# A change to a kernel

A Trainium2 kernel in Tile. Each change is traced through the code before it is run; then its result is given, and at the end why.

## The inputs

From the reference program:

~~~python
D_MODEL = 1024
BATCH = 1
SEQ = 512
DEPTH = 2
GRID_W = 64
CTX_LEN = 256
EPS = 1e-6
CONV_W = 3
W_GROUP = D_MODEL // 4
MIX_WIDTH = 4 * W_GROUP
S5_CH = 16
S5_GROUPS = W_GROUP // S5_CH
S5_STATE = 64
HY_ORDER = 2
HY_BANDS = 16
HY_EMB = 1 + 2 * HY_BANDS
HY_HIDDEN = 64
HY_TARGET = 1e-2
HY_FAST_PCT = 0.3
HY_SLOW_PCT = 1.5
RET_HEADS = 4
RET_DK = W_GROUP // RET_HEADS
RET_DV = W_GROUP // RET_HEADS
RET_CHUNK = 128
RET_ROPE_BASE = 10000.0
RET_DECAY_MIN_EXP = 5.0
RET_DECAY_MAX_EXP = 12.0
MLA_HEADS = 4
MLA_NOPE = 64
MLA_ROPE = 32
MLA_V = W_GROUP // MLA_HEADS
MLA_Q_RANK = 192
MLA_KV_RANK = 128
MLA_QK = MLA_NOPE + MLA_ROPE
Q_BLOCK = 128
ROPE_BASE = 10000.0
D_FF = 2816
OFF_HY = W_GROUP
OFF_RET = OFF_HY + 3 * W_GROUP
OFF_MLA = OFF_RET + 4 * W_GROUP
IN_WIDTH = OFF_MLA + MLA_Q_RANK + MLA_KV_RANK + MLA_ROPE
kernel_name = 'hybrid_parallel_heads_dit_block'
~~~

The reference program's inputs, by name, type and shape:

~~~text
x: float32 [1, 512, 1024]
c: float32 [1, 1024]
ctx: float32 [1, 256, 1024]
c_ctx: float32 [1024]
ada_w: float32 [2, 1024, 6144]
ada_b: float32 [2, 6144]
norm_g: float32 [2, 4, 1024]
w_in: float32 [2, 1024, 2400]
w_out: float32 [2, 1024, 1024]
s5_lam_re: float32 [2, 2, 16, 64]
s5_lam_im: float32 [2, 2, 16, 64]
s5_log_dt: float32 [2, 2, 16]
s5_b_re: float32 [2, 2, 16, 64, 16]
s5_b_im: float32 [2, 2, 16, 64, 16]
s5_c_re: float32 [2, 2, 16, 16, 64]
s5_c_im: float32 [2, 2, 16, 16, 64]
s5_d: float32 [2, 256]
s5_glu_w: float32 [2, 256, 256]
s5_glu_b: float32 [2, 256]
hy_conv_w: float32 [2, 3, 768]
hy_conv_b: float32 [2, 768]
hy_w1: float32 [2, 33, 64]
hy_b1: float32 [2, 64]
hy_w2: float32 [2, 64, 64]
hy_b2: float32 [2, 64]
hy_w3: float32 [2, 64, 1024]
hy_freq: float32 [2, 64]
hy_deltas: float32 [2, 1024]
hy_bias: float32 [2, 2, 256]
ret_decay_exp: float32 [2, 2, 4]
ret_gn_g: float32 [2, 256]
mla_q_norm_g: float32 [2, 192]
mla_kv_norm_g: float32 [2, 128]
mla_w_uq: float32 [2, 192, 384]
mla_w_ukv: float32 [2, 128, 512]
ffn_w_up: float32 [2, 1024, 5632]
ffn_conv_w: float32 [2, 3, 5632]
ffn_conv_b: float32 [2, 5632]
ffn_w_down: float32 [2, 2816, 1024]
~~~

## The kernel

This version passes the check below. Parts that the changes do not touch are left out, as marked.

~~~python
import math
from contextlib import ExitStack, contextmanager
import numpy as np
import concourse.bass as bass
import concourse.tile as tile
from concourse import mybir
from concourse._compat import with_exitstack
F32 = mybir.dt.float32
F32R = mybir.dt.float32r
I32 = mybir.dt.int32
AF = mybir.ActivationFunctionType
ALU = mybir.AluOpType
AX = mybir.AxisListType
PSUM = bass.MemoryType.PSUM
DRAM = bass.MemoryType.DRAM
L = 2
D = 1024
NC, NL = 256, 512
NT = NC + NL
KD = D // 128
DFF = 2816
NFF = DFF // 128
EPS = 1e-6
NCH = NT // 8
MAGIC = 12582912.0
TWO_PI = 6.283185
# ... lines 27 to 29 left out
FFG = [4, 2, 4, 4, 4, 4]
WPRIO = 300
W_ADA, W_H, W_A, W_A2, W_B = 1, 5, (2, 2), (1, 1), (2, 2)
W_PREP, W_SPEC, ORDER = 5, 3, ("rs", "sr")
JOBS = ("grmh", "hrmg")
REUSE = "pool"
QUEUES = "ssssassssp"
W_START = "xaxapxsapasapasaaa"
TLS = False
W_FF = 1
N_OPEN = (3, 3)
NMM = 4
def _c(a):
    return np.ascontiguousarray(a, dtype=np.float32)
def _dft_tables(n):
    n2 = 2 * n
    R = n2 // 128
# ... lines 47 to 83 left out
def _consts():
# ... lines 85 to 96 left out
    for n, nm in ((NL, "l"), (NC, "c")):
# ... lines 98 to 110 left out
    col = np.tile(np.arange(64), NL // 64).astype(f)
# ... lines 112 to 120 left out
def _pt(v):
    v = np.asarray(v)
    n = v.shape[-1] // 128
    return np.moveaxis(v.reshape(v.shape[:-1] + (n, 128)), -1, 0)
def _wtiles(w, nk):
    l, k, n = w.shape
    return _c(w.reshape(l, nk, 128, n // 128, 128).transpose(0, 3, 2, 1, 4))
# ... lines 128 to 138 left out
    kr = np.arange(m0 + 320, m0 + 352)
# ... lines 140 to 174 left out
    def dup(v):
        v = v.transpose(3, 0, 1, 2)
        return np.concatenate([v, v], 0).reshape(128, L, 32)
    def pair(v):
        v = v.reshape(L, 2, 8, 2, 64).transpose(3, 4, 0, 1, 2)
        return v.reshape(128, L, 16)
# ... lines 181 to 196 left out
FILL, W_T = (8, 17), 1
@with_exitstack
def tile_kernel(ctx, tc, I, out, dbg=None, upto=None):
    nc = tc.nc
    act, dve, pe, pool, sp = nc.scalar, nc.vector, nc.tensor, nc.gpsimd, nc.sync
    qa, qs, qv, qb, qy, qh, qc, qm, qw, qp = [dict(s=sp, a=act, p=pool)[c] for c in QUEUES]
    names = [0]
    def nm(s):
        names[0] += 1
        return f"{s}_{names[0]}"
    def new(p, shape, tag, dt=F32, **kw):
        return p.tile(list(shape), dt, tag=tag, name=nm(tag), **kw)
    def mkpool(name, **kw):
        return tc.tile_pool(name=nm(name), bufs=1, reuse_waits=REUSE, **kw)
    def tap(name, ap, a, b, k=None):
        if dbg is not None and name in dbg:
            d = dbg[name] if k is None else dbg[name][:, k]
            sp.dma_start(d[..., a:b], ap)
    con = ctx.enter_context(tc.tile_pool(name="con", bufs=1))
    dr = ctx.enter_context(tc.tile_pool(name="dr", bufs=1, space=DRAM))
    wp = ctx.enter_context(tc.tile_pool(name="wp", bufs=1))
    hp = ctx.enter_context(tc.tile_pool(name="hp", bufs=1))
    psp = ctx.enter_context(tc.tile_pool(name="psp", bufs=1, space=PSUM))
    def mm_ps():
        return new(psp, [128, 512], "mm", bufs=NMM)
    def sm_ps():
        return new(psp, [128, 512], "sm", bufs=8 - NMM)
    def st_tile(dt=F32):
        return new(wp, [128, NT], "st", dt, bufs=4)
    def cload(name, shape):
        t = new(con, shape, "c_" + name)
        late_loads.append((t, I[name]))
        return t
    late_loads = []
    ident = cload("k_ident", [128, 128])
# ... lines 232 to 239 left out
    ones64 = new(con, [128, 64], "ones64")
# ... lines 241 to 251 left out
    OFF, LEN = (0, NC), (NC, NL)
    SUBS = {0: [(0, 0)], 1: [(1, 0), (1, 256)]}
    def load_raw(src, n=1024):
        raw = new(wp, [128, 1024], "wr", bufs=3)
        qw.dma_start(raw[:, :n], src)
        return raw
    def split_w(raw, hi, lo):
        act.copy(hi, raw)
        dve.tensor_tensor(lo, raw, hi.bitcast(F32), ALU.subtract)
    def load_w(src):
        with tc.high_priority(offset=WPRIO):
            raw = load_raw(src)
            hi = new(wp, [128, 1024], "wh", F32R, bufs=3)
            lo = new(wp, [128, 1024], "wl", F32R, bufs=3)
            split_w(raw, hi, lo)
        return hi, lo
    def blk(w, n=128):
        return lambda k: (w[0][:, k * n:(k + 1) * n], w[1][:, k * n:(k + 1) * n])
    def passes(W, ks):
        n = len(ks)
        for i, k in enumerate(ks):
            wh, wl = W(k)
            yield wh, k, 0, i == 0, False
            yield wh, k, 1, False, False
            yield wl, k, 0, False, i == n - 1
    def dense(W, X, ks, segs, fine=False, outs=None):
# ... lines 278 to 290 left out
        def __init__(self, W, X, ks, segs, room):
            self.a, self.room, self.outs = (W, X, ks), room, {1: mm_ps()}
            self.todo = [x for s in segs for x in SUBS[s]]
        def part(self, s, h):
            W, X, ks = self.a
            if s not in self.outs:
                self.outs[s] = self.room()
            for w, k, j, f, z in passes(W, ks):
                pe.matmul(self.outs[s][:, h:h + 256], w, X(k, s, j)[:, h:h + 256], start=f, stop=z)
            self.todo.remove((s, h))
        def rest(self):
            while self.todo:
                self.part(*self.todo[0])
            return self.outs
    def ctx_room():
        b = []
        def room():
            if not b:
                ps = mm_ps()
                b.extend((ps[:, 256:], ps[:, :256]))
            return b.pop()
        return room
    opened = {}
    def open_jobs(keys, srcs, H, segs):
        room = ctx_room()
        for k, src in zip(keys, srcs):
            opened[k] = Job(blk(load_w(src)), of(H), range(KD), segs(k), room)
        subs = [x for s in (1, 0) for x in SUBS[s]]
        for x in subs[:-1] if any(0 in segs(k) for k in keys) else subs[:1]:
            for k in keys:
                opened[k].part(*x)
                yield
    def product(key, src, H, segs):
        if key in opened:
            return opened.pop(key).rest()
        return dense(blk(load_w(src)), of(H), range(KD), segs)
    def of(H):
        return lambda k, s, j: H[s][j][:, k]
    def split(hi, lo, src):
        act.copy(hi, src)
        dve.tensor_tensor(lo, src, hi.bitcast(F32), ALU.subtract)
    def rsqrt_cols(p, src, n):
        v = new(p, [128, n], "rq_v")
        y = new(p, [128, n], "rq_y")
        a = new(p, [128, n], "rq_a")
        dve.tensor_scalar(v, src, EPS, None, ALU.add)
        dve.tensor_scalar(y.bitcast(I32), v.bitcast(I32), 1, 0x7FFFFFFF, ALU.logical_shift_right, ALU.bitwise_xor)
        dve.tensor_scalar(y, y, 2.0 ** -65.6, None, ALU.mult)
        for _ in range(3):
            dve.tensor_tensor(a, y, y, ALU.mult)
            dve.scalar_tensor_tensor(a, a, -0.5, v, ALU.mult, ALU.mult)
            dve.scalar_tensor_tensor(y, a, 1.5, y, ALU.add, ALU.mult)
        return y
    def rs_rows(p, items, chunks, w=1):
        ps = sm_ps()
        n = len(chunks) * w
        for i, c in enumerate(chunks):
            for j, (ap, rhs) in enumerate(items):
                pe.matmul(ps[:, i * w:(i + 1) * w], ap[:, c * 128:(c + 1) * 128], rhs,
                          start=(j == 0), stop=(j == len(items) - 1))
        return rsqrt_cols(p, ps[:, :n], n)
    def rs_bcast(ps, rs, cols):
        for i, c in enumerate(cols):
            pe.transpose(ps[:, i * 128:(i + 1) * 128], rs[:, c:c + 1].to_broadcast([128, 128]), ident)
    def conv3(u, outs, vw, segs):
        for s in segs:
            ps, o, m = outs[s], OFF[s], LEN[s]
            act.activation(u[:, o:o + m], ps, AF.Identity, bias=vw[:, 3:4], scale=vw[:, 1:2])
            dve.scalar_tensor_tensor(u[:, o + 1:o + m], ps[:, 0:m - 1], vw[:, 0:1], u[:, o + 1:o + m], ALU.mult, ALU.add)
            dve.scalar_tensor_tensor(u[:, o:o + m - 1], ps[:, 1:m], vw[:, 2:3], u[:, o:o + m - 1], ALU.mult, ALU.add)
    def dtile(shape, tag):
        return new(dr, shape, tag)
# ... lines 363 to 374 left out
    def flush_loads():
        for t, src in late_loads:
            sp.dma_start(t, src)
        late_loads.clear()
    def ada_setup():
        c2 = new(con, [128, KD, 32], "ada_c")
        dve.memset(c2, 0.0)
        craw = cload("c", [128, KD, 2])
        flush_loads()
        act.activation(c2[:, :, 0:2], craw, AF.Silu)
        return c2
# ... lines 386 to 388 left out
        ps = sm_ps()
# ... lines 390 to 433 left out
    def sincos(ang, k, out_):
        dve.tensor_scalar(ang[:, 1], ang[:, 0], 0.25, None, ALU.add)
        dve.tensor_scalar(k, ang, MAGIC, MAGIC, ALU.add, ALU.subtract)
        dve.tensor_tensor(ang, ang, k, ALU.subtract)
        act.activation(out_, ang, AF.Sin, scale=TWO_PI)
    def s5_prep(l, p):
# ... lines 440 to 462 left out
        A = [(trig[:, 1, 256 * w:256 * w + 256], trig[:, 0, 256 * w:256 * w + 256]) for w in range(2)]
# ... lines 464 to 490 left out
        for h in range(2):
            for d in (1, 0):
                g = slice(16 * d + 8 * h, 16 * d + 8 * h + 8)
                BC = new(p, [128, 4, 8, 16], "q_BC")
# ... lines 495 to 504 left out
                PB = new(p, [128, 8, 8, 16], "q_PB")
# ... lines 506 to 552 left out
        act.activation(dec, xr, AF.Exp, scale=8.0)
# ... lines 554 to 605 left out
    def hy_spectra(l, p, n, nmx, dst):
        R = 2 * n // 128
# ... lines 608 to 617 left out
        def sine(ps, b, o):
            t = new(p, [64, 2, n], "y_kk")
            a, k = t[:, 0], t[:, 1]
            dve.tensor_scalar(a, ps, b, hs[:, 2:3], ALU.add, ALU.mult)
            dve.tensor_scalar(k, a, INV_2PI, MAGIC, ALU.mult, ALU.add)
            dve.tensor_scalar(k, k, MAGIC, None, ALU.subtract)
            for cw in (CW1, CW2, CW3):
                dve.scalar_tensor_tensor(a, k, -cw, a, ALU.mult, ALU.add)
            dve.tensor_scalar(a, a, 3.141592, -3.141592, ALU.min, ALU.max)
            act.activation(o, a, AF.Sin)
        h1 = new(p, [64, n], "y_win")
        h2 = new(p, [64, n], "y_h2")
        ps = sm_ps()
# ... lines 631 to 633 left out
        ps = sm_ps()
# ... lines 635 to 637 left out
        for o in range(2):
# ... lines 639 to 671 left out
            S = new(p, [128, T2, 256], "y_S")
# ... lines 673 to 677 left out
            for cl in range(R // 2):
# ... lines 679 to 681 left out
                B = lambda i: tb[:, i * 128:(i + 1) * 128]
# ... lines 683 to 704 left out
    def long_conv(p, z, n, nmx, K, o, tg):
        R = 2 * n // 128
        zo = z
        def al(nm_, shape):
            if nm_ == "pl" and tg["ri"] is None:
                return st_tile()[:, :512].rearrange("p (a b) -> p a b", a=2)
            return new(p, shape, tg["u" if nm_ == "pl" else "o"], bufs=2)
        def pair():
            t = new(p, [128, 2, 2, 256], tg["pr"]) if tg["pr"] else \
                new(wp, [128, 1024], "wr", bufs=3).rearrange("p (x a b) -> p x a b", x=2, a=2)
            return t[:, 0], t[:, 1]
        gp = planes(al, z, R)
        Y = []
        def back(cl, B, ri):
            RE, IM = ri[:, 0], ri[:, 1]
            ps = sm_ps()
            f = ((4, RE, 5, IM), (6, RE, 7, IM)) if cl == 0 else ((3, RE, 5, IM), (4, RE, 3, IM))
            for dst, (b0, x0, b1, x1) in zip((ps[:, :256], ps[:, 256:]), f):
                pe.matmul(dst, B(b0), x0, start=True, stop=False)
                pe.matmul(dst, B(b1), x1, start=False, stop=True)
            y = new(p, [128, 2, 256], tg["y"], bufs=tg["ny"])
            act.copy(fl(y), ps)
            Y.append(y)
        pend = None
        for cl in range(R // 2):
            tb = new(wp, [128, 1024], "ar", bufs=3)
            qh.dma_start(tb, I["k_tab" + nmx][cl])
            B = lambda i, tb=tb: tb[:, i * 128:(i + 1) * 128]
# ... lines 733 to 735 left out
            P, Q = pl[:, 0], pl[:, 1]
# ... lines 737 to 756 left out
        if R == 4:
            A, B = Y
# ... lines 759 to 765 left out
        E, O = new(p, [128, 256], tg["o"], bufs=2), new(p, [128, 256], tg["o"], bufs=2)
# ... lines 767 to 783 left out
    def hyena(l, p, put, s, tg):
        n, t0, nmx = LEN[s], OFF[s], "cl"[s]
        K = hy_K[l] if s else hy_Kc
# ... lines 787 to 818 left out
    def s5_in(l, inproj):
        for i in range(2):
            o = inproj(i, (1, 0), True)
            t = st_tile().rearrange("p (j n) -> p j n", j=8)
            tv = t.rearrange("p j n -> p n j")
            act.copy(tv[:, 32:96], o[1].rearrange("p (n j) -> p n j", j=8))
            act.copy(tv[:, 0:32], o[0].rearrange("p (n j) -> p n j", j=8))
            u = s5_u[l][128 * i:128 * i + 128]
            qs.dma_start(u[:, :, 0:96], t)
            qs.dma_start(u[:, :, 96:128], t[:, :, 0:32])
    def s5_run(l, p, put, segs, busy=lambda: False):
# ... lines 830 to 832 left out
        U = new(p, [128, 16, 128], "A_U")
        T = new(p, [128, 16, 128], "A_T")
# ... lines 835 to 838 left out
        def states(qt, d):
            SB = new(p, [128, 4, 128], "A_SB", bufs=2)
            qc.dma_start(fl(SB), s5_SB[l][d][:, 512 * qt:512 * qt + 512])
            CA = new(p, [128, 4, 128], "A_CA", bufs=2)
# ... lines 843 to 855 left out
            GT = new(p, [128, 2, 2, 192], "A_GT", bufs=2)
            HS = new(p, [128, 2, 2, 192], "A_HS", bufs=2)
            G, t, S = GT[:, 0], GT[:, 1], HS[:, 1]
            H = HS[:, 0].rearrange("p r (e n) -> p r e n", e=2)
# ... lines 860 to 875 left out
        def outputs(qt, d, CA, H):
# ... lines 877 to 894 left out
            Y = out_["Y"]
# ... lines 896 to 899 left out
        pend = None
# ... lines 901 to 944 left out
        act.activation(x, e, AF.Exp, scale=-math.log(2.0))
# ... lines 946 to 963 left out
    def ret_rope(t, rr):
        sw = st_tile()[:, :NL]
        for b in range(4):
            act.copy(sw[32 * b:32 * b + 32], t[32 * (b ^ 1):32 * (b ^ 1) + 32, NC:])
        dve.tensor_tensor(sw, sw, rr[:, 1], ALU.mult)
        dve.tensor_tensor(t[:, NC:], t[:, NC:], rr[:, 0], ALU.mult)
        dve.tensor_tensor(t[:, NC:], t[:, NC:], sw, ALU.add)
    def ret(l, p, put, segs):
        full = 0 in segs
        s0 = 0 if full else NC
# ... lines 974 to 998 left out
        for pr in range(2):
# ... lines 1000 to 1092 left out
    def mla(l, p, segs, busy=lambda: False):
        full = 0 in segs
        s0 = 0 if full else NC
        def lent(shape, alt, dt=F32):
            if alt == "st":
                return st_tile(dt)
            if alt in ("wr", "ar"):
                return new(wp, shape, alt, bufs=3)
            return new(p, shape, alt, dt, bufs=2)
        P = []
        for i in (2, 0, 1):
            t = lent([128, NT], "st") if i == 2 else new(p, [128, NT], f"B_P{i}")
            z = s0 if i == 0 else 0
            qm.dma_start(t[:, z:], pd[l][16 + i][:, z:])
            P.append(t)
        P = [P[1], P[2], P[0]]
# ... lines 1109 to 1116 left out
        qm.dma_start(mr, I["k_mrope"])
        sq = lent([128, NT], "B_Q")
        act.activation(sq, kn, AF.Square)
        rk = rs_rows(p, [(sq, ones[:, 2:3])], range(6))
        def scale(t, r, g, rs, c0, z):
            for b in range(z, NT, 512):
                m = min(512, NT - b)
                ps = sm_ps()
                rs_bcast(ps, rs, range(b // 128 - c0, (b + m) // 128 - c0))
                dve.scalar_tensor_tensor(t[:r, b:b + m], t[:r, b:b + m], g, ps[:r, :m], ALU.mult, ALU.mult)
        scale(kn, 128, mlag[:, l, 2:3], rk, 0, 0)
        yield
        sq0, sq1 = lent([128, NT], "B_Q"), lent([64, NT], "B_R")
        act.activation(sq0[:, s0:], P[0][:, s0:], AF.Square)
        act.activation(sq1[:, s0:], P[1][0:64, s0:], AF.Square)
        rq = rs_rows(p, [(sq0, ones[:, 1:2]), (sq1, ones[0:64, 1:2])], range(s0 // 128, 6))
        for i, r in ((0, 128), (1, 64)):
            scale(P[i], r, mlag[:r, l, i:i + 1], rq, s0 // 128, s0)
        yield
        vt = new(p, [128, 6, 4, 64], "B_v")
        for J2 in range(3):
            ps = sm_ps()
            for j in range(2):
                J = 2 * J2 + j
                pe.matmul(ps[:, j * 256:(j + 1) * 256], kn[:, 128 * J:128 * J + 128], wk[:, 256:512], start=True, stop=True)
            act.copy(vt[:, 2 * J2:2 * J2 + 2], ps.rearrange("p (j h e) -> p j h e", j=2, h=4))
        kr = P[1]
        dve.tensor_tensor(kr[64:96, NC:], P[1][64:96, NC:], mr[64:96, 0], ALU.mult)
        t = lent([128, NL], "B_o")
        dve.tensor_tensor(t[64:96], P[1][96:128, NC:], mr[96:128, 1], ALU.mult)
        dve.tensor_tensor(kr[64:96, NC:], kr[64:96, NC:], t[64:96], ALU.add)
        krs = new(p, [128, NT], "B_kr", F32R)
        act.copy(krs[64:96], kr[64:96])
        dve.tensor_tensor(krs[0:32], kr[64:96], krs.bitcast(F32)[64:96], ALU.subtract)
        act.activation(krs[96:97], kr[96:97], AF.Copy, bias=1.0, scale=0.0)
        act.activation(krs[32:33], kr[32:33], AF.Copy, bias=0.0, scale=0.0)
        yield
        def qproj(m, s):
            ps = mm_ps()[:, :LEN[s]]
            c = slice(128 * m, 128 * m + 128)
            cs = slice(OFF[s], OFF[s] + LEN[s])
            pe.matmul(ps, wq[0][:, c], P[0][:, cs], start=True, stop=False)
            pe.matmul(ps, wq[1][:, c], P[1][0:64, cs], start=False, stop=True)
            return ps
        def kproj(pr, s):
            ps = mm_ps()[:, :LEN[s]]
            pe.matmul(ps, wk[:, 128 * pr:128 * pr + 128], kn[:, OFF[s]:OFF[s] + LEN[s]], start=True, stop=True)
            return ps
        while busy():
            yield
        qr = lent([128, NT], "st")
        if full:
            act.copy(qr[:, 0:NC], qproj(2, 0))
        t = lent([128, NL], "B_o")
        dve.tensor_tensor(qr[:, NC:], qproj(2, 1), mr[:, 0], ALU.mult)
        dve.tensor_tensor(t, qproj(3, 1), mr[:, 1], ALU.mult)
        dve.tensor_tensor(qr[:, NC:], qr[:, NC:], t, ALU.add)
        qrh, qrl = lent([128, NT], "st", F32R), lent([128, NT], "st", F32R)
        split(qrh[:, s0:], qrl[:, s0:], qr[:, s0:])
        yield
        return qproj, kproj, vt, krs, qrh, qrl
    def mla_heads(l, p, put, segs, pre):
        qproj, kproj, vt, krs, qrh, qrl = pre
        s0 = 0 if 0 in segs else NC
        sc = 96 ** -0.5
        def hilo(dst, rows, cs, ps, src):
            act.copy(dst[0][rows, cs], ps[src])
            dve.tensor_tensor(dst[1][rows, cs], ps[src], dst[0].bitcast(F32)[rows, cs], ALU.subtract)
        def score(ps, a, b):
            pe.matmul(ps, a[0], b[0], start=True, stop=False)
            pe.matmul(ps, a[0], b[1], start=False, stop=False)
            pe.matmul(ps, a[1], b[0], start=False, stop=True)
        QK = []
        def maxima(pr):
            for h in (2 * pr, 2 * pr + 1):
                Q = [new(p, [97, NT], t, F32R, bufs=2) for t in ("B_Q", "B_R")]
                K = [new(wp, [97, NT], t, F32R, bufs=3) for t in ("wh", "wl")]
                for x, y in zip(Q, (qrh, qrl)):
                    pool.dma_start(x[64:96, s0:], y[32 * h:32 * h + 32, s0:])
                for x, r in zip(K, (64, 0)):
                    pool.dma_start(x[64:97], krs[r:r + 33])
                QK.append((Q, K))
            for s in (1, 0):
                cs = slice(OFF[s], OFF[s] + LEN[s])
                kps = kproj(pr, s)
                for hh in range(2):
                    hilo(QK[2 * pr + hh][1], slice(0, 64), cs, kps, slice(64 * hh, 64 * hh + 64))
                if s in segs:
                    qps = qproj(pr, s)
                    for hh in range(2):
                        hilo(QK[2 * pr + hh][0], slice(0, 64), cs, qps, slice(64 * hh, 64 * hh + 64))
                yield
            for hh in range(2):
                Q, K = QK[2 * pr + hh]
                mx, mf = new(p, [128, 4, 2], "m_mx", bufs=2), new(p, [128, 6], "m_mf", bufs=2)
                for s in segs:
                    n, c0 = LEN[s], OFF[s] // 128
                    for c in range(n // 128):
                        qc = [x[0:96, OFF[s] + c * 128:OFF[s] + c * 128 + 128] for x in Q]
                        for j in ((0,) if s == 0 else (1, 0)):
                            ps = mm_ps()[:, :LEN[j]]
                            score(ps, qc, [x[0:96, OFF[j]:OFF[j] + LEN[j]] for x in K])
                            dve.tensor_reduce(mf[:, c:c + 1] if s == 0 else mx[:, c, j:j + 1], ps, AX.X, ALU.max)
                        if c % 2:
                            yield
                    if s == 1:
                        dve.tensor_reduce(mf[:, 2:6], mx, AX.X, ALU.max)
                yield
                for s in segs:
                    n, c0 = LEN[s], OFF[s] // 128
                    pm = sm_ps()
                    for c in range(n // 128):
                        pe.matmul(pm[0:1, c * 128:(c + 1) * 128], mf[:, c0 + c:c0 + c + 1], ident, start=True, stop=True)
                    cs = slice(OFF[s], OFF[s] + n)
                    act.mul(Q[0][96:97, cs], pm[0:1, :n], -1.0)
                    dve.scalar_tensor_tensor(Q[1][96:97, cs], pm[0:1, :n], -1.0, Q[0].bitcast(F32)[96:97, cs], ALU.mult, ALU.subtract)
                yield
        def attend(pr, s, J, nj, pTs, po, acc):
            n = LEN[s]
            for hh in range(2):
                pe.matmul(po[64 * hh:64 * hh + 64, :n], vt[:, J, 2 * pr + hh], pTs[hh][:, :n], start=(J == 0), stop=(J == nj - 1))
            if J < nj - 1:
                return
            ps = sm_ps()
            for hh in range(2):
                pe.matmul(ps[64 * hh:64 * hh + 64, :n], ones64, acc[hh][:, :n], start=True, stop=True)
            o = new(p, [128, 512], "B_o", bufs=2)
            dve.reciprocal(o[:, :n], ps[:, :n])
            dve.tensor_tensor(o[:, :n], po[:, :n], o[:, :n], ALU.mult)
            put("catm", pr, s, o[:, :n])
        def values(pr):
            pend = []
            for s in segs:
                n = LEN[s]
                cs = slice(OFF[s], OFF[s] + n)
                nj = 6 if s else 2
                po = sm_ps()
                acc = [new(p, [128, 512], "B_a", bufs=2) for _ in range(2)]
                for J in range(nj):
                    pTs = []
                    for hh in range(2):
                        Q, K = QK[2 * pr + hh]
                        ps = mm_ps()[:, :n]
                        score(ps, [x[:, J * 128:J * 128 + 128] for x in K], [x[:, cs] for x in Q])
                        pT = new(p, [128, 512], "B_p", bufs=4)
                        act.activation(pT[:, :n], ps, AF.Exp, scale=sc)
                        pTs.append(pT)
                    if J:
                        for hh in range(2):
                            (pool, dve)[hh].tensor_tensor(acc[hh][:, :n], (acc if J > 1 else old)[hh][:, :n], pTs[hh][:, :n], ALU.add)
                    old = pTs
                    pend.append((pr, s, J, nj, pTs, po, acc))
                    if len(pend) > 1:
                        attend(*pend.pop(0))
                    yield
            while pend:
                attend(*pend.pop(0))
            yield
        for pr in range(2):
            yield from maxima(pr)
            yield from values(pr)
    class Rms:
        def __init__(self, p):
            self.p, self.ps, self.k = p, sm_ps(), 0
        def feed(self, sq):
            for i in range(sq.shape[1]):
                q = 32 * (self.k % 4)
                pe.matmul(self.ps[q:q + 32, :256], ones32, sq[:, i], start=(self.k < 4), stop=(self.k >= KD - 4))
                self.k += 1
        def done(self):
            row = new(con, [128, 256], "n_row", bufs=2)
            act.copy(row, self.ps[:, :256])
            yield
            pc = sm_ps()
            for i in range(2):
                pe.matmul(pc[:, i:i + 1], row[:, i * 128:(i + 1) * 128], ones[:, 0:1], start=True, stop=True)
            rs = rsqrt_cols(self.p, pc[:, :2], 2)
            yield
            ps = sm_ps()
            rs_bcast(ps, rs, range(2))
            return ps[:, :256]
    def norm_sums(p, x, t):
        rms = Rms(p)
        n = t[0].shape[1]
        for i in range(KD // n):
            act.activation(t[i], x[:, n * i:n * i + n], AF.Square)
            rms.feed(t[i])
        return (yield from rms.done())
    def norm_h(x, rb, H, l, which, s, h, t):
        md, der = mods[l]
        r = 1 if s == 0 else 0
        hh, hl = (z[:, :, h:h + 256] for z in H[s])
        for k in range(KD):
            sh, g = md[:, 24 * which + k, r:r + 1], der[:, 2 * which, k, r:r + 1]
            dve.scalar_tensor_tensor(t[:, k], x[:, k], g, rb, ALU.mult, ALU.mult)
            act.activation(hh[:, k], t[:, k], AF.Identity, bias=sh)
            dve.scalar_tensor_tensor(hl[:, k], t[:, k], sh, hh.bitcast(F32)[:, k], ALU.add, ALU.subtract)
    def norm_half(t, H, which, s, h, i):
        md, der = mods[0]
        r = 1 if s == 0 else 0
        q = slice(h, h + 256)
        sh = md[:, 24 * which + 4 * i:24 * which + 4 * i + 4, r]
        g = der[:, 2 * which, 4 * i:4 * i + 4, r]
        hh, hl = H[s]
        ks = slice(4 * i, 4 * i + 4)
        for k in range(4):
            if k % 2:
                dve.tensor_scalar(t[:, k], t[:, k], g[:, k:k + 1], sh[:, k:k + 1], ALU.mult, ALU.add)
            else:
                act.activation(t[:, k], t[:, k], AF.Identity, bias=sh[:, k:k + 1], scale=g[:, k:k + 1])
        act.copy(hh[:, ks, q], t)
        dve.tensor_tensor(hl[:, ks, q], t, hh.bitcast(F32)[:, ks, q], ALU.subtract)
# ... lines 1329 to 1356 left out
    def htiles(segs):
        H = {}
        for s in segs:
            H[s] = tuple(new(hp, [128, KD, LEN[s]], f"H{s}{j}", F32R) for j in "hl")
        return H
    def run(g, n=None, pr=0):
        for _ in iter(int, 1) if n is None else range(n):
            try:
                if pr:
                    with tc.high_priority(offset=pr):
                        next(g)
                else:
                    next(g)
            except StopIteration:
                return False
        return True
    def now(g):
        while True:
            try:
                next(g)
            except StopIteration as e:
                return e.value
    live = []
    def step():
        live[:] = [g for g in live if run(g, 1)]
    def drain(*fill):
        while live:
            for g in fill:
                run(g, 1)
            step()
        run(fill[0])
    def weave(*gs):
        gs = list(gs)
        while gs:
            gs = [g for g in gs if run(*g)]
    lgam = None
    H = htiles((0, 1))
    for l in range(L):
        segs = (1, 0) if l == 0 else (1,)
        s0 = 0 if l == 0 else NC
        subs = [x for s in segs for x in SUBS[s]]
        def inproj(i, sg, fine=False):
            if i in opened:
                return opened.pop(i).rest()
            return dense(blk(load_w(fl(I["w_in"][l, i]))), of(H), range(KD), sg, fine)
        C = None
        Wo, outp, early_m = [], {}, set()
        KP, KR = (4, 5, 0, 1, 6, 7), (2, 3)
        KI = {"cat5": 0, "cath": 2, "catr": 4, "catm": 6}
        early = {}
        def to_c(k, s, ap):
            nonlocal C
            if C is None:
                C = htiles(segs)
            split(C[s][0][:, k], C[s][1][:, k], ap)
        def put(name, i, s, ap):
            a, b, k = OFF[s], OFF[s] + LEN[s], KI[name] + i
            tap(f"{name}_{l}", ap, a, b, i)
            if left:
                sp.dma_start(cat_d[l][k][:, a:b], ap)
                early.setdefault(k, []).append(s)
            else:
                to_c(k, s, ap)
        def collect():
            for k in sorted(early):
                t = st_tile()
                a = OFF[min(early[k])]
                b = max(OFF[s] + LEN[s] for s in early[k])
                sp.dma_start(t[:, a:b], cat_d[l][k][:, a:b])
                for s in early[k]:
                    to_c(k, s, t[:, OFF[s]:OFF[s] + LEN[s]])
                yield
        def more(l=l):
            for b in (1, 2):
                yield from ada(l, b)
        if l == 0:
            ga = more()
        with ExitStack() as base, ExitStack() as esl, ExitStack() as esr:
            pr_ = base.enter_context(mkpool("rope"))
# ... lines 1436 to 1439 left out
            if l == 0:
                psx = esl.enter_context(mkpool("spec"))
                pq = esr.enter_context(mkpool("prep", side="right"))
                def spectra():
                    yield from hy_spectra(0, psx, NC, "c", hy_Kc)
                    yield from hy_spectra(0, psx, NL, "l", hy_K[0])
                prep, spec = s5_prep(0, pq), spectra()
                bg = (prep, spec)
                with mkpool("start", side="right") as px:
                    g0 = ada(0, 0)
                    X = []
                    for i, (s, h) in enumerate(subs):
                        x = new(px, [128, KD, 256], "x", bufs=3)
                        for k in range(0, KD, 4):
                            sp.dma_start(x[:, k:k + 4], I["x"][:, k:k + 4, OFF[s] + h:OFF[s] + h + 256])
                        X.append(x)
                        if i == 0:
                            c2 = ada_setup()
                    def xnorm(x):
                        t = [new(px, [128, 2, 256], "t", bufs=2) for _ in range(4)]
                        rb = now(norm_sums(px, x, t))
                        for k in range(0, KD, 4):
                            dve.tensor_tensor(x[:, k:k + 4], x[:, k:k + 4], rb.unsqueeze(1).to_broadcast([128, 4, 256]), ALU.mult)
# ... lines 1463 to 1478 left out
            def ip_hyena(i):
                u = st_tile()
                conv3(u, inproj(2 + i, segs), hyv[:, l, i], segs)
                qv.dma_start(pd[l][2 + i][:, s0:], u[:, s0:])
            def ip_copy(i, sg, fn=None, scale=None):
                o, t = inproj(i, sg), st_tile()
                for s in sg:
                    d = t[:, OFF[s]:OFF[s] + LEN[s]]
                    if fn is None:
                        act.activation(d, o[s], AF.Copy, scale=scale or 1.0)
                    else:
                        act.activation(d, o[s], fn)
                return t
            def ip_save(i, sg, **kw):
                t = ip_copy(i, sg, **kw)
                z = OFF[min(sg)]
                qs.dma_start(pd[l][i][:, z:], t[:, z:])
            def ip_rope(i, sg, scale):
                t = ip_copy(i, sg, scale=scale)
                ret_rope(t, rr)
                z = OFF[min(sg)]
                qv.dma_start(pd[l][i][:, z:], t[:, z:])
            def ip_v():
                W = [load_w(I["w_v"][l, i]) for i in range(2)]
# ... lines 1503 to 1516 left out
            J = {
# ... lines 1518 to 1525 left out
            def chain_a(p):
                for c in ORDER[l]:
                    if c == "s":
                        yield from s5_run(l, p, put, segs)
                    else:
                        while not (have("r") and have("g")):
                            yield
                        yield from ret(l, p, put, segs)
                while spec or not have("h"):
                    yield
                if l == 0:
                    yield from hyena(l, p, put, 0, dict(v="A_U", x1=None, o="A_CA", y="A_SB", ny=2, kt="A_GT", u="A_HS", ri=None, pr=None))
            def chain_h(p):
                while not have("h"):
                    yield
                yield from hyena(l, p, put, 1, dict(v="h_v", x1="h_x", o="h_o", y="h_y", ny=4, kt="h_kt", u="h_u",
                                                    ri="h_ri", nri=2, pr="h_pr"))
            def chain_b(p):
                pre = yield from mla(l, p, segs, lambda: left)
                yield from mla_heads(l, p, put, segs, pre)
                if l == 0:
                    stage[0] = 1
                    yield from hyena(l, p, put, 1, dict(v="B_v", x1=None, o="B_o", y="B_p", ny=4, kt="B_Q", u="B_R", ri=None, pr=None))
            stage = [0]
            gA = gB = gC = gH = gT = None
            def early_out():
                for m in range(3):
                    Wo.append(load_w(fl(I["w_out"][l, m])))
                yield
                for m, (s, h) in [(m, x) for x in subs for m in range(2)] + [(2, subs[0])]:
                    if m % 2 == 0:
                        outp[s, h, m // 2] = mm_ps()
                    d = outp[s, h, m // 2][:, (m % 2) * 256:(m % 2) * 256 + 256]
                    early_m.add((s, h, m))
                    for i, (w, k, j, f, z) in enumerate(passes(blk(Wo[m]), KP)):
                        pe.matmul(d, w, C[s][j][:, k, h:h + 256], start=f and m % 2 == 0, stop=False)
                        if i in FILL:
                            yield
            def ahead():
                nonlocal prep, spec, ga, gA, gB, gC, gH, gT
                if prep and not run(prep, W_PREP):
                    prep = None
                if spec and not run(spec, W_SPEC):
                    spec = None
                if l and gH is not False:
                    if gH is None:
                        gH = chain_h(esl.enter_context(mkpool("Hy")))
                    if not run(gH, W_H):
                        gH = False
                if ga and not run(ga, W_ADA):
                    ga = None
                if not prep and gA is not False:
                    if gA is None:
                        esr.close()
                        gA = chain_a(esr.enter_context(mkpool("A", side="right")))
                    if not run(gA, W_A[l] if left else W_A2[l]):
                        gA = False
                if not spec and not (l and gH is not False) and have("m") and gB is not False:
                    if gB is None:
                        esl.close()
                        base.close()
                        gB = chain_b(esl.enter_context(mkpool("B")))
                    if not run(gB, 1 if left else W_B[l]):
                        gB = False
                if not left and gC is not False:
                    gC = gC or collect()
                    if not run(gC, 1):
                        gC = False
                if stage[0] and gT is not False:
                    gT = gT or early_out()
                    if not run(gT, W_T):
                        gT = False
                return bool(left or ga or gT or any(g is not False for g in (gA, gB, gC)))
            while ahead():
                if left:
                    left.pop(0)[1]()
        if True:
            with mkpool("T") as p:
                W = []
                for m in range(8):
                    if m < 3:
                        W.append(Wo[m] if Wo else load_w(fl(I["w_out"][l, m])))
# ... lines 1608 to 1613 left out
                H = {}
                for s, h in subs:
                    x = new(p, [128, KD, 256], "x", bufs=2)
                    t0 = OFF[s] + h
                    sp.dma_start(x, (I["x"] if l == 0 else xs_d)[:, :, t0:t0 + 256])
                    y = new(p, [128, KD, 256], "y", bufs=2)
# ... lines 1620 to 1622 left out
                    for m2 in range(4):
                        ps = outp[s, h, m2] if (s, h, m2) in outp else mm_ps()
                        for m in range(2):
                            e = (s, h, 2 * m2 + m) in early_m
                            for w, k, j, f, z in passes(blk(W[2 * m2 + m]), KR if e else KP + KR):
                                pe.matmul(ps[:, m * 256:(m + 1) * 256], w, C[s][j][:, k, h:h + 256],
                                          start=f and not e and m == 0, stop=z and m == 1)
                            step()
                            if last is not None:
                                rms.feed(last)
                                last = None
                        last = sq[:, 2 * m2:2 * m2 + 2]
                        act.activation(fl(last), ps, AF.Square)
                        for m in (2 * m2, 2 * m2 + 1):
                            act.activation(y[:, m], ps[:, (m % 2) * 256:(m % 2) * 256 + 256], AF.Copy,
                                           scale=mods[l][1][:, 1, m, 1 - s:2 - s])
                    if s not in H:
                        H.update(htiles((s,)))
                    def save(x, ks, t0=t0):
                        sp.dma_start(xs_d[:, ks, t0:t0 + 256], x[:, ks])
                        tap(f"x1_{l}", x, t0, t0 + 256)
                    live.append(finish(p, x, y, rms, last, l, 0, s, h, True, save, (H, l, 1)))
                n = N_OPEN[l]
                ga = ada(1, 0) if l == 0 else iter(())
                drain(open_jobs([("up", i) for i in range(n)], [fl(I["w_up"][l, i]) for i in range(n)], H, lambda k: segs), ga)
            with mkpool("F") as p:
                y = new(p, [128, KD, NT], "y")
                def prep1():
                    yield from ga
                    with mkpool("ps") as pq:
                        yield from s5_prep(1, pq)
                    with mkpool("ph") as pq:
                        yield from hy_spectra(1, pq, NL, "l", hy_K[1])
                g = prep1() if l == 0 else iter(())
                t0, off = 0, 0
                def down(gi, gn, mid, off):
                    w = gn * 128
                    per = 1024 // w
                    X = lambda k, s, j: mid[k][j][:, OFF[s]:OFF[s] + LEN[s]]
                    for m in range(KD):
                        if m % per == 0:
                            W = load_w(I["w_down"][l][:, off + m * w:off + (m + per) * w])
# ... lines 1665 to 1704 left out
                with mkpool("E") as p2:
                    W = []
# ... lines 1707 to 1737 left out
                        def save(x, ks, tk=tk):
                            tap(f"x2_{l}", x, tk, tk + 256)
                            if l < L - 1:
                                sp.dma_start(xs_d[:, ks, tk:tk + 256], x[:, ks])
                            else:
                                sp.dma_start(out[:, ks, tk - NC:tk - NC + 256], x[:, ks])
# ... lines 1744 to 1748 left out
                    H = Hn
def _build(nc, arrays, dbg=None, upto=None):
    I = {k: nc.dram_tensor("in_" + k, v.shape, mybir.dt.from_np(v.dtype), kind="ExternalInput").ap() for k, v in arrays.items()}
    out = nc.dram_tensor("out_x", [128, KD, NL], F32, kind="ExternalOutput").ap()
    with tile.TileContext(nc, schedule_with_timeline_sim=TLS) as tc:
        tile_kernel(tc, I, out, dbg, upto)
def kernel(**inputs):
    import concourse.bacc as bacc
    from concourse.bass_utils import run_bass_kernel_spmd
    arrays = _layout(inputs)
    nc = bacc.Bacc("TRN2", target_bir_lowering=False, num_devices=1)
    _build(nc, arrays)
    r = run_bass_kernel_spmd(nc, [{"in_" + k: v for k, v in arrays.items()}], core_ids=[0])
    o = r.results[0]["out_x"]
    return np.ascontiguousarray(o.transpose(2, 1, 0).reshape(1, NL, D))
~~~

## The check

Each version is built for the chip and then run in the instruction-level simulator with its race detector on. The run must end, and the outputs must be finite and agree with the reference within bounds. A version can fail by a data race, a semaphore race, a deadlock, NaN or inf, wrong values, a read of memory that it has not written, or a refusal by the build. The simulator fills memory that was never written with NaN and refuses most reads of bytes that still belong to an earlier tile. Tile gives a tile its slot at its first write; tiles of one tag take their slots in the order in which the code first writes them, while other ready work may be reordered; a deadlock over slots is found when the kernel is built. The race detector takes semaphore waits and drains, with what follows from them, as order. Queue order serves between TensorE's matmuls and transposes, except in the row-tile case below; on another engine it does not order a compute instruction's write after an earlier compute instruction's read, whatever the distance. It also counts as data races, when nothing orders them, two engines on one PSUM bank and 32-partition quadrant, reads included; two matmuls from different row tiles of one tiling mode into one bank and quadrant; and two Pool instructions in which different Q7 cores both read or both write the same 16 partitions, the cores being counted from each operand's start partition. A wait on an engine's compute instruction covers its earlier compute instructions. Most reads of SBUF or PSUM bytes last written under another tensor's name are refused, padding included.

## Change 1, to the kernel above

~~~diff
--- before.py
+++ after.py
@@ -1148,8 +1148,6 @@
         krs = new(p, [128, NT], "B_kr", F32R)
         act.copy(krs[64:96], kr[64:96])
         dve.tensor_tensor(krs[0:32], kr[64:96], krs.bitcast(F32)[64:96], ALU.subtract)
-        act.activation(krs[96:97], kr[96:97], AF.Copy, bias=1.0, scale=0.0)
-        act.activation(krs[32:33], kr[32:33], AF.Copy, bias=0.0, scale=0.0)
         yield
         def qproj(m, s):
             ps = mm_ps()[:, :LEN[s]]
@@ -1186,95 +1184,108 @@
             pe.matmul(ps, a[0], b[0], start=True, stop=False)
             pe.matmul(ps, a[0], b[1], start=False, stop=False)
             pe.matmul(ps, a[1], b[0], start=False, stop=True)
-        QK = []
-        def maxima(pr):
+        def operands(pr):
+            QK = []
             for h in (2 * pr, 2 * pr + 1):
-                Q = [new(p, [97, NT], t, F32R, bufs=2) for t in ("B_Q", "B_R")]
-                K = [new(wp, [97, NT], t, F32R, bufs=3) for t in ("wh", "wl")]
+                Q = [new(p, [96, NT], t, F32R, bufs=2) for t in ("B_Q", "B_R")]
+                K = [new(wp, [96, NT], t, F32R, bufs=3) for t in ("wh", "wl")]
                 for x, y in zip(Q, (qrh, qrl)):
                     pool.dma_start(x[64:96, s0:], y[32 * h:32 * h + 32, s0:])
                 for x, r in zip(K, (64, 0)):
-                    pool.dma_start(x[64:97], krs[r:r + 33])
+                    pool.dma_start(x[64:96], krs[r:r + 32])
                 QK.append((Q, K))
             for s in (1, 0):
                 cs = slice(OFF[s], OFF[s] + LEN[s])
                 kps = kproj(pr, s)
                 for hh in range(2):
-                    hilo(QK[2 * pr + hh][1], slice(0, 64), cs, kps, slice(64 * hh, 64 * hh + 64))
+                    hilo(QK[hh][1], slice(0, 64), cs, kps, slice(64 * hh, 64 * hh + 64))
                 if s in segs:
                     qps = qproj(pr, s)
                     for hh in range(2):
-                        hilo(QK[2 * pr + hh][0], slice(0, 64), cs, qps, slice(64 * hh, 64 * hh + 64))
+                        hilo(QK[hh][0], slice(0, 64), cs, qps, slice(64 * hh, 64 * hh + 64))
                 yield
+            return QK
+        def scores(QK, s, c):
+            cs = slice(OFF[s] + 128 * c, OFF[s] + 128 * c + 128)
+            long, short = [None, None], None
             for hh in range(2):
-                Q, K = QK[2 * pr + hh]
-                mx, mf = new(p, [128, 4, 2], "m_mx", bufs=2), new(p, [128, 6], "m_mf", bufs=2)
-                for s in segs:
-                    n, c0 = LEN[s], OFF[s] // 128
-                    for c in range(n // 128):
-                        qc = [x[0:96, OFF[s] + c * 128:OFF[s] + c * 128 + 128] for x in Q]
-                        for j in ((0,) if s == 0 else (1, 0)):
-                            ps = mm_ps()[:, :LEN[j]]
-                            score(ps, qc, [x[0:96, OFF[j]:OFF[j] + LEN[j]] for x in K])
-                            dve.tensor_reduce(mf[:, c:c + 1] if s == 0 else mx[:, c, j:j + 1], ps, AX.X, ALU.max)
-                        if c % 2:
-                            yield
-                    if s == 1:
-                        dve.tensor_reduce(mf[:, 2:6], mx, AX.X, ALU.max)
+                Q, K = QK[hh]
+                q = [x[:, cs] for x in Q]
+                if s:
+                    long[hh] = mm_ps()
+                    score(long[hh], q, [x[:, NC:] for x in K])
+                if short is None:
+                    short = mm_ps()
+                score(short[:, 256 * hh:256 * hh + 256], q, [x[:, 0:NC] for x in K])
+            nm = []
+            for hh in range(2):
+                parts = [short[:, 256 * hh:256 * hh + 256]] + ([long[hh]] if s else [])
+                mx = new(p, [128, 4], "m_mx", bufs=4)
+                for i, ap in enumerate(parts):
+                    dve.tensor_reduce(mx[:, i:i + 1], ap, AX.X, ALU.max)
+                if s:
+                    dve.tensor_scalar(mx[:, 2:3], mx[:, 0:1], mx[:, 1:2], -sc, ALU.max, ALU.mult)
+                else:
+                    dve.tensor_scalar(mx[:, 2:3], mx[:, 0:1], -sc, None, ALU.mult)
+                nm.append((parts, mx))
+            return nm
+        def exps(s, nm):
+            Ps = []
+            for parts, mx in nm:
+                P = new(p, [128, NT], "B_p", bufs=4)
+                sm = new(p, [128, 2], "m_mf", bufs=4)
+                for i, ap in enumerate(parts):
+                    act.activation(P[:, NC:] if i else P[:, 0:NC], ap, AF.Exp, bias=mx[:, 2:3], scale=sc, accum_out=sm[:, i:i + 1])
+                if s:
+                    dve.tensor_tensor(sm[:, 0:1], sm[:, 0:1], sm[:, 1:2], ALU.add)
+                dve.reciprocal(sm[:, 0:1], sm[:, 0:1])
+                w = NT if s else NC
+                dve.tensor_scalar(P[:, :w], P[:, :w], sm[:, 0:1], None, ALU.mult)
+                Ps.append(P)
+            return Ps
+        def turned(s, Ps):
+            Ts = []
+            for P in Ps:
+                T = new(p, [128, NT], "B_p", bufs=4)
+                for a, b in ((0, 512), (512, NT)) if s else ((0, NC),):
+                    ps = sm_ps()
+                    for j in range(a, b, 128):
+                        pe.transpose(ps[:, j - a:j - a + 128], P[:, j:j + 128], ident)
+                    (dve.tensor_copy if a else act.copy)(T[:, a:b], ps[:, :b - a])
+                Ts.append(T)
+            return Ts
+        acc = {}
+        def values(pr, s, c, Ts):
+            if c == 0:
+                acc[s] = sm_ps()
+            nj = 6 if s else 2
+            for J in range(nj):
+                for hh in range(2):
+                    pe.matmul(acc[s][64 * hh:64 * hh + 64, 128 * c:128 * c + 128], vt[:, J, 2 * pr + hh],
+                              Ts[hh][:, 128 * J:128 * J + 128], start=(J == 0), stop=(J == nj - 1))
+            if c == LEN[s] // 128 - 1:
+                o = new(p, [128, 512], "B_o", bufs=2)
+                act.copy(o[:, :LEN[s]], acc[s][:, :LEN[s]])
+                put("catm", pr, s, o[:, :LEN[s]])
+        for pr in range(2):
+            QK = yield from operands(pr)
+            units = [(s, c) for s in segs for c in range(LEN[s] // 128)]
+            Ps = pend = None
+            for i in range(len(units) + 1):
+                nm = None
+                if i < len(units):
+                    nm = scores(QK, *units[i])
+                    yield
+                if pend:
+                    values(pr, *pend)
+                    pend = None
+                if i:
+                    pend = (*units[i - 1], turned(units[i - 1][0], Ps))
+                if nm:
+                    Ps = exps(units[i][0], nm)
                 yield
-                for s in segs:
-                    n, c0 = LEN[s], OFF[s] // 128
-                    pm = sm_ps()
-                    for c in range(n // 128):
-                        pe.matmul(pm[0:1, c * 128:(c + 1) * 128], mf[:, c0 + c:c0 + c + 1], ident, start=True, stop=True)
-                    cs = slice(OFF[s], OFF[s] + n)
-                    act.mul(Q[0][96:97, cs], pm[0:1, :n], -1.0)
-                    dve.scalar_tensor_tensor(Q[1][96:97, cs], pm[0:1, :n], -1.0, Q[0].bitcast(F32)[96:97, cs], ALU.mult, ALU.subtract)
-                yield
-        def attend(pr, s, J, nj, pTs, po, acc):
-            n = LEN[s]
-            for hh in range(2):
-                pe.matmul(po[64 * hh:64 * hh + 64, :n], vt[:, J, 2 * pr + hh], pTs[hh][:, :n], start=(J == 0), stop=(J == nj - 1))
-            if J < nj - 1:
-                return
-            ps = sm_ps()
-            for hh in range(2):
-                pe.matmul(ps[64 * hh:64 * hh + 64, :n], ones64, acc[hh][:, :n], start=True, stop=True)
-            o = new(p, [128, 512], "B_o", bufs=2)
-            dve.reciprocal(o[:, :n], ps[:, :n])
-            dve.tensor_tensor(o[:, :n], po[:, :n], o[:, :n], ALU.mult)
-            put("catm", pr, s, o[:, :n])
-        def values(pr):
-            pend = []
-            for s in segs:
-                n = LEN[s]
-                cs = slice(OFF[s], OFF[s] + n)
-                nj = 6 if s else 2
-                po = sm_ps()
-                acc = [new(p, [128, 512], "B_a", bufs=2) for _ in range(2)]
-                for J in range(nj):
-                    pTs = []
-                    for hh in range(2):
-                        Q, K = QK[2 * pr + hh]
-                        ps = mm_ps()[:, :n]
-                        score(ps, [x[:, J * 128:J * 128 + 128] for x in K], [x[:, cs] for x in Q])
-                        pT = new(p, [128, 512], "B_p", bufs=4)
-                        act.activation(pT[:, :n], ps, AF.Exp, scale=sc)
-                        pTs.append(pT)
-                    if J:
-                        for hh in range(2):
-                            (pool, dve)[hh].tensor_tensor(acc[hh][:, :n], (acc if J > 1 else old)[hh][:, :n], pTs[hh][:, :n], ALU.add)
-                    old = pTs
-                    pend.append((pr, s, J, nj, pTs, po, acc))
-                    if len(pend) > 1:
-                        attend(*pend.pop(0))
-                    yield
-            while pend:
-                attend(*pend.pop(0))
+            values(pr, *pend)
             yield
-        for pr in range(2):
-            yield from maxima(pr)
-            yield from values(pr)
     class Rms:
         def __init__(self, p):
             self.p, self.ps, self.k = p, sm_ps(), 0
@@ -1403,11 +1414,12 @@
         Wo, outp, early_m = [], {}, set()
         KP, KR = (4, 5, 0, 1, 6, 7), (2, 3)
         KI = {"cat5": 0, "cath": 2, "catr": 4, "catm": 6}
-        early = {}
+        early, filled = {}, set()
         def to_c(k, s, ap):
             nonlocal C
             if C is None:
                 C = htiles(segs)
+            filled.add((k, s))
             split(C[s][0][:, k], C[s][1][:, k], ap)
         def put(name, i, s, ap):
             a, b, k = OFF[s], OFF[s] + LEN[s], KI[name] + i
@@ -1591,11 +1603,11 @@
                     gC = gC or collect()
                     if not run(gC, 1):
                         gC = False
-                if stage[0] and gT is not False:
+                if stage[0] and gT is not False and all((k, s) in filled for k in KP for s in segs):
                     gT = gT or early_out()
                     if not run(gT, W_T):
                         gT = False
-                return bool(left or ga or gT or any(g is not False for g in (gA, gB, gC)))
+                return bool(left or ga or gT or (stage[0] and gT is None) or any(g is not False for g in (gA, gB, gC)))
             while ahead():
                 if left:
                     left.pop(0)[1]()
~~~

### Trace

1. Hunks in the diff's order.
 - `mla`: the two one-row writes to `krs[96:97]` and `krs[32:33]` go.
 - `mla_heads`: Q and K shrink from 97 to 96 rows (tags `B_Q`, `B_R`, `wh`, `wl`). Scores put queries on partitions. `scores` takes up to three `mm` banks, `exps` uses `B_p` [128, NT] with `m_mx` and `m_mf` at four buffers, `turned` uses `sm` banks and `B_p`, and `values` keeps one `sm` bank per segment. Tag `B_a` and the pool adds disappear from these lines.
 - `to_c`: a Python set `filled` records each (k, s).
 - `ahead`: `early_out` starts only when `filled` covers KP, and the loop continues while it has not started.

2. Removed rows: does anything still read them? K loads `krs[r:r + 32]` with r = 64 and 0, rows 64..95 and 0..31. Row 64..95 is written by `act.copy(krs[64:96], kr[64:96])`, rows 0..31 by the subtract. The tiles now have 96 rows and no row 96 is named. Closed.

3. Are all Q and K bytes written? K rows 64..95 come by DMA over all 768 columns; rows 0..63 come from `hilo` for s = 1 and 0. Q is written from s0 on. At l = 1 s0 = 256, and the units are only s = 1, so `cs` starts at 256. Q's columns 0..255 are not read. K is read as `x[:, NC:]` and `x[:, 0:NC]`, both written. `QK[hh]` is indexed 0 and 1 because QK is now per pair. Closed.

4. Operand slots. Pair 0 takes two slots each of `B_Q` and `B_R` (of two) and two each of `wh` and `wl` (of three). Pair 1 reuses them; their last readers are pair 0's `scores`, all written earlier. `early_out`'s three `load_w` come after `stage[0] = 1`, hence after both pairs. Closed.

5. `scores`, unit (1, 0): `long[0]` takes an `mm` bank for 512 columns, `short` the next with columns 0..255, `long[1]` a third, then columns 256..511 of `short`. Does the second start in `short` harm the first half? The Trainium skill's PSUM page says a first matmul clears the bank's bits and leaves data. Head 0's three-matmul group is complete by then, so nothing adds to it later. For s = 0 only `short` is used and `parts` omits `long`. Closed.

6. `short` is read by VectorE (maxima) and by ScalarE (Exp). Could head 0's Exp overlap head 1's reduce in that bank? Both reduces are written before `exps`, and the bank tracker serializes any two engines on one bank of a tensor. No such pair is left unordered.

7. Statistics. `mx` columns 0 and 1 are written by reduces, column 2 by `tensor_scalar` with a [128,1] SBUF scalar and an immediate: max, then times -sc. For s = 0 only columns 0 and 2 are used. Exp computes exp(sc·x − sc·max), at most 1. `accum_out` goes to SBUF `sm[:, i:i+1]`, which the ScalarE supports with pointer bias; column 1 is read only when s = 1. The row sum is at least 1, so the reciprocal is finite. The scaling of P in place is same-address. Closed.

8. Layout. P is [query, key] with context keys first. Each `pe.transpose` makes T[:, 128J..] = [key, query], and `vt[:, J]` holds the same 128 keys. For s = 0, width 256 and nj = 2 agree. Turned chunks are 512 columns at most, then 256, each within one bank. The fp32 transpose against `ident` is the form `rs_bcast` has. Output rows 64·hh are the head's values, already normalised, so no division is missing.

9. `acc[s]`: is accumulation broken by interleaved heads? J = 0 starts head 0 in quadrants 0–1 and head 1 in quadrants 2–3. Bits clear by bank and quadrant, so they are independent. Chunk 1's start clears bits of finished chunk 0 columns, data kept. All use 128 contraction rows, one row tile. After c = 3 (or 1) the bank is copied and put. Closed.

10. `B_p`, four slots: unit 0 writes P0a, P0b. Trip i = 1 writes T0a, T0b, then P1a, P1b after P0's transposes. Trip i = 2 runs `values` on T0, then T1 takes those slots, then P2 takes P1's. At i = 6 no scores; `values` of unit 4, then `turned` of unit 5, and after the loop `values(pr, *pend)` ends it. Every slot's release is written before its next claimant. `m_mx` and `m_mf` have two live of four. Closed.

11. The `sm` tag has four slots: `acc` holds one, each turned chunk one until its copy. `acc[1]` is released by its copy before `acc[0]` matters. The earlier code also kept `po` open across yields. Within `mla_heads` no cycle appears.

12. The `mm` tag has four slots, and now three are held across a yield. Could another chain meet them? With W_B = 2 the two calls per `ahead` can end on the yield after `scores`, so `gA` runs between. One slot remains. A tile of `gA` that waits for a second slot is served by `exps`, which needs the maxima and `B_p` slots freed by `turned`, which needs an `sm` slot. A cycle requires `gA` to hold one `mm` tile while needing another, and to gate an `sm` write on both. Hyena's visible `back` uses `sm` only; the bodies of `ret` and `s5_run` are left out, so this stays a possibility and not a finding.

13. `early_out` takes all four `mm` slots (three for subs, one for m = 2) until T. Are there later `mm` users? Its start now waits for C rows 4, 5, 0, 1, 6, 7, so ret, s5 and mla have already put their results; hyena remains, which ran beside `early_out` before. Per layer-0 pair the yields fall from 21 to 16, so mla could finish before `gA`; the guard prevents reads of C not yet written. Closed.

14. Can the guard spin forever? Puts made while `left` is non-empty go to `early`, and `collect` passes each to `to_c`; later puts fill directly. Both segments of each k in KP arrive at layer 0. At layer 1 `stage[0]` stays 0. The added return term covers the wait. Closed.

15. Space: `B_p` grows 4 × (3072 − 2048) = 4096 bytes, `B_a` of 2 × 2048 = 4096 leaves the printed lines, and `m_mx` and `m_mf` go from 128 to 256 padded bytes. Net about 128 bytes per partition. `ones64` loses this reader but is harmless. Closed.

16. Weighing. No printed line gives a race, an unwritten read or a value error. The riskiest new access is the three `mm` banks kept across a yield; they close with `exps`, whose slots are freed by `turned` written before it. The residual risk is a slot cycle with the unseen `ret`, then an unseen space limit. The forecast is a pass.

Verdict before the run: it passes the check (chance of passing: 73 in 100).

### Result

The version passed the check. It also gave the right result on a Trainium2 chip.

## Why change 1 passed

A near version read memory that it had not written, or went out of bounds:

~~~text
RuntimeError: Attempt to read data for sbuf tensor H1h_706_3410 (id: 485) accessed memory that's potentially conflicting with
  - H1h_91_168 (line 208, id: 24)
~~~

From that version to this one:

~~~diff
--- before.py
+++ after.py
@@ -1415,9 +1415,10 @@
         KP, KR = (4, 5, 0, 1, 6, 7), (2, 3)
         KI = {"cat5": 0, "cath": 2, "catr": 4, "catm": 6}
-        early = {}
+        early, filled = {}, set()
         def to_c(k, s, ap):
             nonlocal C
             if C is None:
                 C = htiles(segs)
+            filled.add((k, s))
             split(C[s][0][:, k], C[s][1][:, k], ap)
         def put(name, i, s, ap):
@@ -1603,9 +1604,9 @@
                     if not run(gC, 1):
                         gC = False
-                if stage[0] and gT is not False:
+                if stage[0] and gT is not False and all((k, s) in filled for k in KP for s in segs):
                     gT = gT or early_out()
                     if not run(gT, W_T):
                         gT = False
-                return bool(left or ga or gT or any(g is not False for g in (gA, gB, gC)))
+                return bool(left or ga or gT or (stage[0] and gT is None) or any(g is not False for g in (gA, gB, gC)))
             while ahead():
                 if left:
~~~

The place most easily broken is the start of `early_out`. It runs once `stage[0] = 1`, after `mla_heads`, and its matmuls read `C[s][j][:, k, h:h + 256]` for every k in `KP = (4, 5, 0, 1, 6, 7)`. Those rows come from `to_c`, called by `put` or `collect`. Rows 4, 5, 0 and 1 belong to `ret` and `s5_run` in `chain_a`, which is not ordered before `mla_heads` in the code's order.

The change shortens the heads from 21 yields per layer-0 pair to 16, so 32 in place of 42. At `W_B` = 2 that is about five fewer rounds of `ahead`, each one step of `chain_a` at `W_A2` = 1. In the old kernel only this pacing protected the reads.

The near version lacks `filled` and the `all(...)` test. Its message has `H1h_706_3410` read over bytes of `H1h_91_168`. Likely these are `C[1][0]` and the input `H[1][0]`, sharing tag `H1h`; the message names neither row nor instruction.

The deciding rule, from the message and the check, is that most reads of bytes that still belong to an earlier tile are refused, as this one was. `filled.add((k, s))`, tested for all `KP` and `segs`, puts the writes first; `stage[0] and gT is None` keeps the loop alive meanwhile.

The trace in hindsight. The forecast was right. Step 13 decided it: it recounts 21 to 16 yields correctly and names the guard that "prevents reads of C not yet written"; step 14 shows that the guard ends. 

Step 16 ranks the three `mm` banks as the riskiest access, whereas the near run shows that the unguarded `early_out` is what fails. Step 12's slot cycle with the left-out bodies of `ret` and `s5_run` was an open doubt; the finished build and run settle it for this version. The space doubt in step 16 is settled too. Correct output on the chip was reported separately from the simulator pass.

To carry over. When a change shortens one of several interleaved generators, check each consumer started by its end for rows that another generator writes; test the written rows themselves, as `filled` does, not the pacing.
